# A change to a kernel

A Trainium2 kernel in Tile. Each change is traced through the code before it is run; then its result is given, and at the end why.

## The inputs

From the reference program:

~~~python
D_MODEL = 1024
BATCH = 1
SEQ = 256
DEPTH = 2
MIX_WIDTH = D_MODEL
N_HEADS = 8
QK_NOPE_DIM = 64
QK_ROPE_DIM = 32
V_HEAD_DIM = 64
Q_LORA_RANK = 384
KV_LORA_RANK = 256
ATTN_WIDTH = N_HEADS * V_HEAD_DIM
ROPE_THETA = 10000.0
Q_BLOCK = 128
CONV_WIDTH = MIX_WIDTH - ATTN_WIDTH
CONV_GROUPS = 8
CONV_K = 3
PROJ_SPLITS = (Q_LORA_RANK, KV_LORA_RANK, QK_ROPE_DIM, CONV_WIDTH, CONV_WIDTH, CONV_WIDTH)
PROJ_WIDTH = sum(PROJ_SPLITS)
D_FF = 2816
FFN_RESIDUAL = 0.5
N_MOD = 9
EPS = 1e-6
kernel_name = "hybrid_mla_shortconv_macaron_adaln"
_drawn_inputs = setup_inputs
def setup_inputs(seed: int = 0) -> dict:
    key = jax.random.key(seed)
    ks = iter(jax.random.split(key, 32))
    L, D = DEPTH, D_MODEL
    def nrm(shape, scale):
        return jax.random.normal(next(ks), shape, jnp.float32) * scale
    def gain(shape):
        return 1.0 + nrm(shape, 0.05)
    x = nrm((BATCH, SEQ, D), 1.0)
    c = nrm((BATCH, D), 1.0)
    offset = jax.random.randint(next(ks), (BATCH, 1), 0, 4096, dtype=jnp.int32)
    positions = offset + jnp.arange(SEQ, dtype=jnp.int32)[None, :]
    return {
        "x": x, "c": c, "positions": positions,
        "w_ada": nrm((L, D, N_MOD * D), 0.3 * D ** -0.5),
        "b_ada": nrm((L, N_MOD * D), 0.01),
        "ffn1_norm": gain((L, D)),
        "ffn1_w_gu": nrm((L, D, 2 * D_FF), D ** -0.5),
        "ffn1_w_down": nrm((L, D_FF, D), D_FF ** -0.5),
        "mix_norm": gain((L, D)),
        "w_in": nrm((L, D, PROJ_WIDTH), D ** -0.5),
        "q_a_norm": gain((L, Q_LORA_RANK)),
        "w_uq": nrm((L, Q_LORA_RANK, N_HEADS * (QK_NOPE_DIM + QK_ROPE_DIM)), Q_LORA_RANK ** -0.5),
        "kv_a_norm": gain((L, KV_LORA_RANK)),
        "w_ukv": nrm((L, KV_LORA_RANK, N_HEADS * (QK_NOPE_DIM + V_HEAD_DIM)), KV_LORA_RANK ** -0.5),
        "conv_w": nrm((L, CONV_K, CONV_WIDTH), CONV_K ** -0.5),
        "attn_out_norm": gain((L, ATTN_WIDTH)),
        "conv_out_norm": gain((L, CONV_WIDTH)),
        "w_o": nrm((L, MIX_WIDTH, D), MIX_WIDTH ** -0.5),
        "ffn2_norm": gain((L, D)),
        "ffn2_w_gu": nrm((L, D, 2 * D_FF), D ** -0.5),
        "ffn2_w_down": nrm((L, D_FF, D), D_FF ** -0.5),
        "final_norm": gain((D,)),
    }
def setup_inputs(seed=0):
    import zlib
    import numpy as np
    out = dict(_drawn_inputs(seed))
    spreads = {}
    factors = {'q_a_norm': 2.984, 'ffn2_norm': 2.702}
    for name, (base, spread) in spreads.items():
        noise = np.random.default_rng([zlib.crc32(name.encode()), seed]).standard_normal(out[name].shape)
        drawn = base * np.exp(spread * noise) if base else spread * noise
        out[name] = __import__('jax').numpy.asarray(drawn.astype(out[name].dtype))
    for name, factor in factors.items():
        out[name] = (out[name] * factor).astype(out[name].dtype)
    return out
~~~

## The kernel

This version passes the check below.

~~~python
import math
from contextlib import ExitStack
from fractions import Fraction
import numpy as np
import concourse.bass as bass
import concourse.tile as tile
from concourse import mybir
from concourse._compat import with_exitstack
F32 = mybir.dt.float32
F32R = mybir.dt.float32r
I32 = mybir.dt.int32
AF = mybir.ActivationFunctionType
ALU = mybir.AluOpType
AX = mybir.AxisListType
P = 128
L = 2
D = 1024
S = 256
KD = D // P
FF = 2816
NJ = FF // P
H = 8
QR = 384
KVR = 256
AW = 512
CW = 512
EPS = 1e-6
CH = 16 * P
NA = 72
SCALE = 96.0 ** -0.5
NEG = -1.0e30
ADA_ORDER = []
for _a, _b in ((1, 0), (2, None), (4, 3), (5, None), (7, 6), (8, None)):
    for _i in range(8):
        ADA_ORDER += [_a * 8 + _i] if _b is None else [_a * 8 + _i, _b * 8 + _i]
SM_L = NA + 8 * 3 + 3 + 2 + 12 + 4 + 4
C_MASK = 0
C_ID = 384
C_W = 512
O_FREQ = L * SM_L + 8
O_SGN = O_FREQ + 1
O_HPI = O_FREQ + 2
SM_W = O_FREQ + 3
INV_FREQ = [float.fromhex(v) for v in (
    "0x1.0000000000000p+0", "0x1.1feb340000000p-1", "0x1.43d1360000000p-2", "0x1.6c310e0000000p-3",
    "0x1.99999a0000000p-4", "0x1.ccab840000000p-5", "0x1.030dc60000000p-5", "0x1.235a720000000p-6",
    "0x1.47ae140000000p-7", "0x1.7089380000000p-8", "0x1.9e7c700000000p-9", "0x1.d22a500000000p-10",
    "0x1.0624de0000000p-10", "0x1.26d42c0000000p-11", "0x1.4b96c00000000p-12", "0x1.74eea60000000p-13")]
TWO_PI = 2 * Fraction("3.14159265358979323846264338327950288419716939937510582097494459")
MAGIC = 12582912.0
def _parts(value, lsbs):
    out = []
    rest = Fraction(value)
    for b in lsbs:
        q = Fraction(round(rest * 2 ** b), 2 ** b)
        out.append(float(q))
        rest -= q
    out.append(float(np.float32(float(rest))))
    return out
def _centred(value):
    v = Fraction(value)
    return v - round(v / TWO_PI) * TWO_PI
def _consts():
    c = np.zeros((P, C_W), np.float32)
    q = np.arange(P)[:, None]
    k = np.arange(P)[None, :]
    tri = np.where(k <= q, 0.0, NEG)
    c[:, 0:128] = tri
    c[:, 256:384] = tri
    c[:, C_ID:C_ID + P] = np.eye(P)
    return c
def _const_cols():
    r = np.arange(P)
    c = np.zeros((P, 3), np.float32)
    c[:, 0] = np.array(INV_FREQ, np.float32)[r % 16]
    c[:, 1] = np.where(r % 32 < 16, -1.0, 1.0)
    c[:, 2] = np.float32(math.pi / 2)
    return c
@with_exitstack
def trunk(ctx: ExitStack, tc, x_d, c_d, pos_d, small_d, cst_d, ada_d, gu1_d, dn1_d, win_d, up_d, wo_d, gu2_d, dn2_d, out_d):
    nc = tc.nc
    one = ctx.enter_context(tc.tile_pool(name="one", bufs=1))
    wp = ctx.enter_context(tc.tile_pool(name="wp", bufs=3))
    wk = ctx.enter_context(tc.tile_pool(name="wk", bufs=2))
    psp = ctx.enter_context(tc.tile_pool(name="psp", bufs=4, space=bass.MemoryType.PSUM))
    ctx.enter_context(tc.manual_schedule(engines={mybir.EngineType.PE, mybir.EngineType.SP, mybir.EngineType.Pool}))
    uid = [0]
    def nm(s):
        uid[0] += 1
        return f"{s}_{uid[0]}"
    def f32(ap):
        return ap.bitcast(F32)
    def ps_tile():
        return psp.tile([P, 2, 512], F32, tag="ps", name=nm("ps"))
    def work(shape, tag, bufs=2, dt=F32):
        return wk.tile(shape, dt, tag=tag, name=nm(tag), bufs=bufs)
    x = one.tile([P, KD, S], F32, name="x")
    cb = one.tile([P, D], F32, name="cb")
    small = one.tile([P, SM_W], F32, name="small")
    cst = one.tile([P, C_W], F32, name="cst")
    uH = one.tile([P, KD, S + 2], F32R, name="uH")
    uL = one.tile([P, KD, S], F32R, name="uL")
    ones = one.tile([P, P], F32, name="ones")
    tq = one.tile([P, S], F32, name="tq")
    tk = one.tile([P, S], F32, name="tk")
    pi = wk.tile([P, S], I32, tag="nt", name="pi", bufs=2)
    nc.sync.dma_start(pi, pos_d.partition_broadcast(P))
    nc.sync.dma_start(small, small_d)
    nc.sync.dma_start(x, x_d)
    nc.sync.dma_start(cb, c_d.partition_broadcast(P))
    nc.scalar.activation(cb, cb, AF.Silu)
    nc.gpsimd.memset(ones, 1.0)
    nc.gpsimd.memset(tq[0:64, :], 1.0)
    def sm(l, off, n=1):
        return small[:, l * SM_L + off:l * SM_L + off + n]
    O_N = {0: NA, 1: NA + 8, 2: NA + 16}
    O_QN, O_KVN, O_CW, O_AN, O_CN = NA + 24, NA + 27, NA + 29, NA + 41, NA + 45
    mods = [one.tile([P, NA], F32, name=f"mod{l}") for l in range(L)]
    order = [(l, t) for l in range(L) for t in ADA_ORDER]
    ada_pos = [0]
    ada_tiles = []
    def ada_load(upto):
        while len(ada_tiles) < min(upto, len(order) // 2):
            c = len(ada_tiles)
            a = wk.tile([P, 2, D], F32, tag="ada", name=nm("ada"), bufs=2)
            nc.sync.dma_start(a.rearrange("p a b -> p (a b)"), ada_d[order[2 * c][0], c % (NA // 2)])
            ada_tiles.append(a)
    def ada(n):
        for _ in range(n):
            i = ada_pos[0]
            if i >= len(order):
                break
            ada_pos[0] += 1
            l, t = order[i]
            ada_load(i // 2 + 1)
            a = ada_tiles[i // 2][:, i % 2, :]
            nc.vector.tensor_tensor_reduce(out=a, in0=a, in1=cb, scale=1.0, scalar=sm(l, t),
                                           op0=ALU.mult, op1=ALU.add, accum_out=mods[l][:, t:t + 1])
        ada_load(ada_pos[0] // 2 + 1)
    stream = []
    for l in range(L):
        stream += [(gu1_d[l, j], CH, 2) for j in range(NJ)]
        stream += [(dn1_d[l, j], CH, 2) for j in range(11)]
        up = [(up_d[l, :, CH + 768 * q:CH + 768 * (q + 1)], 768, 1) for q in range(4)]
        wi = [(win_d[l, j], CH, 2) for j in range(9)]
        stream += wi[0:4] + [(up_d[l, :, 0:CH], CH, 2)] + up[0:1] + wi[4:6] + up[1:2] + wi[6:9] + up[2:4]
        stream += [(wo_d[l, j], CH, 2) for j in range(4)]
        stream += [(gu2_d[l, j], CH, 2) for j in range(NJ)]
        stream += [(dn2_d[l, j], CH, 2) for j in range(11)]
    raws = []
    parts = []
    done = set()
    taken = [0]
    def fetch(upto):
        while len(raws) < min(upto, len(stream)):
            raw = wp.tile([P, CH], F32, tag="raw", name=nm("raw"), bufs=3)
            nc.sync.dma_start(raw[:, :stream[len(raws)][1]], stream[len(raws)][0])
            raws.append(raw)
    def split_next(limit):
        i = len(parts)
        if i >= min(limit, len(stream)) or (i >= 3 and i - 3 not in done):
            return None
        fetch(i + 1)
        n, cuts = stream[i][1], stream[i][2]
        hi = wp.tile([P, CH], F32R, tag="hi", name=nm("hi"), bufs=3)
        lo = wp.tile([P, CH], F32R, tag="lo", name=nm("lo"), bufs=3)
        raw = raws[i]
        parts.append((hi, lo))
        c = n // cuts
        zs = [slice(q * c, (q + 1) * c) for q in range(cuts)]
        def sub(z):
            nc.vector.tensor_tensor(lo[:, z], raw[:, z], f32(hi[:, z]), ALU.subtract)
        def hi_():
            for z in zs:
                nc.scalar.activation(hi[:, z], raw[:, z], AF.Copy)
        return [hi_] + [lambda z=z: sub(z) for z in zs]
    def chunk(ahead=2):
        i = taken[0]
        taken[0] += 1
        while True:
            t = split_next(i + 1 + ahead)
            if t is None:
                break
            for f in t:
                f()
        assert len(parts) > i
        return parts[i]
    def finish(i=None):
        done.add(taken[0] - 1 if i is None else i)
    def mm3(dst, w, t, aH, aL, first, last, ext=0):
        hi, lo = w
        n = S + ext
        wh = hi[:, t * P:(t + 1) * P]
        wl = lo[:, t * P:(t + 1) * P]
        nc.tensor.matmul(dst[:, :n], wh, aH[:, :n], start=first, stop=False, skip_group_check=True)
        nc.tensor.matmul(dst[:, :S], wh, aL, start=False, stop=False, skip_group_check=True)
        nc.tensor.matmul(dst[:, :n], wl, aH[:, :n], start=False, stop=last, skip_group_check=True)
    class Stat:
        def __init__(self, n):
            self.acc = None
            self.n = n
        def add(self, src):
            if self.acc is None:
                self.acc = work([P, S], "acc", 2)
                nc.scalar.activation(self.acc, src, AF.Square)
            else:
                sq = work([P, S], "sq", 2)
                nc.scalar.activation(sq, src, AF.Square)
                nc.vector.tensor_tensor(self.acc, self.acc, sq, ALU.add)
        def rstd(self, tag, bufs=1):
            ps = ps_tile()[:, 0, :S]
            nc.tensor.matmul(ps, ones, self.acc, start=True, stop=True)
            me = work([P, S], "rs_me", 1)
            nc.vector.tensor_scalar(me, ps, 1.0 / self.n, EPS, ALU.mult, ALU.add)
            y = work([P, S], "rs_y", 1)
            nc.scalar.activation(y, me, AF.Abs_reciprocal_sqrt)
            a = work([P, S], "rs_a", 1)
            nc.vector.scalar_tensor_tensor(a, y, -0.5, y, ALU.mult, ALU.mult)
            nc.vector.tensor_tensor(a, a, me, ALU.mult)
            r = work([P, S], tag, bufs)
            nc.vector.scalar_tensor_tensor(r, a, 1.5, y, ALU.add, ALU.mult)
            return r
    def split(dH, dL, src, scale=None):
        if scale is None:
            nc.scalar.activation(dH, src, AF.Copy)
            nc.vector.tensor_tensor(dL, src, f32(dH), ALU.subtract)
        else:
            nc.scalar.activation(dH, src, AF.Copy, scale=scale)
            nc.vector.scalar_tensor_tensor(dL, src, scale, f32(dH), ALU.mult, ALU.subtract)
    class Pre:
        def __init__(self, l, sub):
            self.l, self.sub = l, sub
            self.gs = work([P, 8], "gs", 2)
            self.stat = Stat(D)
        def shift(self, k, n=1):
            return mods[self.l][:, 3 * self.sub * 8 + k:3 * self.sub * 8 + k + n]
        def scales(self, k, n):
            m0 = (3 * self.sub + 1) * 8 + k
            nc.vector.scalar_tensor_tensor(self.gs[:, k:k + n], mods[self.l][:, m0:m0 + n], 1.0,
                                           sm(self.l, O_N[self.sub] + k, n), ALU.add, ALU.mult)
        def prepare(self):
            self.scales(0, KD)
            hcol = uH[:, :, S:S + 1].squeeze(2)
            lcol = uH[:, :, S + 1:S + 2].squeeze(2)
            nc.scalar.activation(hcol, self.shift(0, KD), AF.Copy)
            nc.vector.tensor_tensor(lcol, self.shift(0, KD), f32(hcol), ALU.subtract)
        def tile(self, k):
            split(uH[:, k, :S], uL[:, k, :], x[:, k, :], self.gs[:, k:k + 1])
            self.stat.add(x[:, k, :])
    def gate(l, sub, f):
        g = work([P, 8], "gate", 2)
        m0 = (3 * sub + 2) * 8
        nc.vector.tensor_scalar(g, mods[l][:, m0:m0 + 8], 1.0, f, ALU.add, ALU.mult)
        return g
    def ffn(l, sub, pre, nxt, n_gu, n_dn, first=False):
        with tc.manual_schedule(engines={mybir.EngineType.DVE, mybir.EngineType.Activation}):
            ffn_body(l, sub, pre, nxt, n_gu, n_dn, first)
    def run(fs):
        for f in fs or []:
            f()
    def ffn_body(l, sub, pre, nxt, n_gu, n_dn, first):
        def start(j, pg, pu, r):
            sg = work([P, S], "sg", 2)
            if first:
                nc.scalar.activation(sg, pg, AF.Silu)
                return lambda: nc.vector.tensor_tensor(sg, pu, sg, ALU.mult), sg
            b = work([P, 2], "gb", 2)
            nc.vector.tensor_reduce(b, pg[:, :, S:S + 2], AX.X, ALU.add)
            g2 = work([P, 2, S], "g2", 2)
            nc.vector.tensor_tensor(g2, pg[:, :, :S], r.unsqueeze(1).to_broadcast([P, 2, S]), ALU.mult)
            nc.scalar.activation(sg, g2[:, 0, :], AF.Silu, bias=b[:, 0:1])
            return (lambda: nc.vector.scalar_tensor_tensor(sg, g2[:, 1, :], b[:, 1:2], sg, ALU.add, ALU.mult)), sg
        def hi_act(j, sg):
            nc.scalar.activation(aH[:, j, :], sg, AF.Copy)
        def lo_act(j, sg):
            nc.vector.tensor_tensor(aL[:, j, :], sg, f32(aH[:, j, :]), ALU.subtract)
        def evac(e, n_ada, sp):
            sp = sp or [None, None, None]
            if sp[0]:
                sp[0]()
            if e is None:
                ada(n_ada)
                run([f for f in sp[1:] if f])
                return
            mul, sg = start(*e)
            ada(n_ada)
            run(sp[1:2] if sp[1] else [])
            mul()
            hi_act(e[0], sg)
            run(sp[2:3] if sp[2] else [])
            lo_act(e[0], sg)
        j0 = 0
        todo = []
        if first:
            ro = rope()
            run(ro[:16])
            ro = ro[16:]
            xr = one.tile([P, NJ, S], F32, tag="aL", name=nm("xr"))
            for k in range(KD):
                pre.stat.add(x[:, k, :])
            ada_load(1)
            fetch(1)
            r = pre.stat.rstd("r")
            for k in range(KD):
                nc.vector.tensor_tensor(xr[:, k, :], x[:, k, :], r, ALU.mult)
            pts = [ps_tile() for _ in range(4)]
            ada(2)
            for k in range(KD):
                pre.scales(k, 1)
                hf = work([P, S], "sg", 2)
                nc.vector.tensor_scalar(hf, xr[:, k, :], pre.gs[:, k:k + 1], pre.shift(k), ALU.mult, ALU.add)
                nc.scalar.activation(uH[:, k, :S], hf, AF.Copy)
                sp = split_next(k + 1)
                sp[0]()
                if k + 1 < KD:
                    ada_load(k + 2)
                    fetch(k + 2)
                    ada(1)
                nc.vector.tensor_tensor(uL[:, k, :], hf, f32(uH[:, k, :S]), ALU.subtract)
                run(sp[1:2])
                if k + 1 < KD:
                    ada(1)
                run(sp[2:])
                run(ro[:4])
                ro = ro[4:]
                w = chunk(0)
                for j in range(8):
                    for h in range(2):
                        mm3(pts[j // 2][:, h, (j % 2) * S:(j % 2 + 1) * S], w, 2 * j + h, uH[:, k, :], uL[:, k, :],
                            k == 0 and j % 2 == 0, k == KD - 1)
                finish()
            nc.sync.dma_start(cst, cst_d)
            j0 = 8
        aH = one.tile([P, NJ, S], F32R, tag="aH", name=nm("aH"))
        aL = one.tile([P, NJ, S], F32R, tag="aL", name=nm("aL"))
        if first:
            run(ro)
            run(split_next(taken[0] + 1))
            run(split_next(taken[0] + 2))
            for j in range(8):
                z = slice((j % 2) * S, (j % 2 + 1) * S)
                todo.append((j, pts[j // 2][:, 0, z], pts[j // 2][:, 1, z], None))
        r = None
        ada0 = ada_pos[0]
        for j in range(j0, NJ):
            w = chunk(0)
            fetch(taken[0] + 3)
            pt = ps_tile()
            for k in range(KD):
                for h in range(2):
                    mm3(pt[:, h, :], w, 2 * k + h, uH[:, k, :], uL[:, k, :], k == 0, k == KD - 1, 0 if first else 2)
            while len(todo) > 1:
                evac(todo.pop(0), 0, None)
            n = ada0 + n_gu * (j - j0 + 1) // (NJ - j0) - ada_pos[0]
            sp = split_next(taken[0] + 2)
            evac(todo.pop(0) if todo else None, n, sp)
            finish()
            if r is None and not first:
                r = pre.stat.rstd("r")
            todo.append((j, pt[:, 0, :S], pt[:, 1, :S], None) if first else (j, pt, None, r))
        ada0 = ada_pos[0]
        for m in range(KD):
            ps = ps_tile()[:, 0, :S]
            for k in range(NJ):
                t = m * NJ + k
                if t % 16 == 0:
                    w = chunk(0)
                    fetch(taken[0] + 3)
                    n = ada0 + n_dn * (t // 16 + 1) // 11 - ada_pos[0]
                    if todo:
                        evac(todo.pop(0), n, split_next(taken[0] + 2))
                    else:
                        run(split_next(taken[0] + 2))
                        ada(n)
                    if t == 0:
                        g = gate(l, sub, 0.5)
                        if nxt is not None:
                            nxt.prepare()
                mm3(ps, w, t % 16, aH[:, k, :], aL[:, k, :], k == 0, k == NJ - 1)
                if t % 16 == 15:
                    finish()
            nc.vector.scalar_tensor_tensor(x[:, m, :], ps, g[:, m:m + 1], x[:, m, :], ALU.mult, ALU.add)
            if nxt is not None:
                nxt.tile(m)
            else:
                fin.add(x[:, m, :])
    def mixer(l, pre, nxt):
        mf = one.tile([P, NJ, S], F32, tag="aH", name=nm("mf"))
        mr = one.tile([P, NJ, S], F32R, tag="aL", name=nm("mr"))
        ckv, cq, kp, conv, V, K = mf[:, 0:2], mf[:, 2:5], mf[:, 0], mf[:, 5:9], mf[:, 9:13], mf[:, 13:21]
        attn = mf[:, 0:4]
        ckvH, ckvL, cqH, cqL = mr[:, 0:2], mr[:, 2:4], mr[:, 4:7], mr[:, 7:10]
        atH, atL, cvH, cvL = mr[:, 0:4], mr[:, 10:14], mr[:, 14:18], mr[:, 18:22]
        Vv = V.rearrange("p a b -> p (a b)")
        ident = cst[:, C_ID:C_ID + P]
        st = {"r": None, "n": 0}
        def proj2():
            w = chunk()
            pt = ps_tile()
            for i in range(2):
                for k in range(KD):
                    mm3(pt[:, i, :], w, i * KD + k, uH[:, k, :], uL[:, k, :], k == 0, k == KD - 1, 2)
            finish()
            if st["r"] is None:
                st["r"] = pre.stat.rstd("r")
            b = work([P, 2], "pb", 4)
            nc.vector.tensor_reduce(b, pt[:, :, S:S + 2], AX.X, ALU.add)
            g2 = work([P, 2, S], "g2", 2)
            nc.vector.tensor_tensor(g2, pt[:, :, :S], st["r"].unsqueeze(1).to_broadcast([P, 2, S]), ALU.mult)
            return [(g2[:, i, :], b[:, i:i + 1]) for i in range(2)]
        def plain(dst, gb):
            nc.scalar.activation(dst, gb[0], AF.Identity, bias=gb[1])
        skv, sq_, scv, sat = Stat(KVR), Stat(QR), Stat(CW), Stat(AW)
        part = {}
        def conv_in(gb):
            i, s = divmod(st["n"], 3)
            st["n"] += 1
            if s == 0:
                part["c"] = work([P, S], "cc", 3)
                plain(part["c"], gb)
            elif s == 1:
                cp = work([P, S + 2], "cpad", 2)
                nc.gpsimd.memset(cp[:, 0:2], 0.0)
                nc.vector.scalar_tensor_tensor(cp[:, 2:], gb[0], gb[1], part["c"], ALU.add, ALU.mult)
                wc = [sm(l, O_CW + 4 * q + i) for q in range(3)]
                y = work([P, S], "cy", 2)
                nc.scalar.activation(y, cp[:, 0:S], AF.Copy, scale=wc[0])
                nc.vector.scalar_tensor_tensor(y, cp[:, 1:S + 1], wc[1], y, ALU.mult, ALU.add)
                nc.vector.scalar_tensor_tensor(y, cp[:, 2:S + 2], wc[2], y, ALU.mult, ALU.add)
                part["y"] = y
            else:
                nc.vector.scalar_tensor_tensor(conv[:, i, :], gb[0], gb[1], part["y"], ALU.add, ALU.mult)
                scv.add(conv[:, i, :])
        def conv2():
            for gb in proj2():
                conv_in(gb)
        def cq_in(i, gb):
            plain(cq[:, i, :], gb)
            sq_.add(cq[:, i, :])
            split(cqH[:, i, :], cqL[:, i, :], cq[:, i, :], sm(l, O_QN + i))
        for i, gb in enumerate(proj2()):
            plain(ckv[:, i, :], gb)
            skv.add(ckv[:, i, :])
        for i, gb in enumerate(proj2()):
            cq_in(i, gb)
        rkv = skv.rstd("rh", 2)
        gb = proj2()
        cq_in(2, gb[0])
        kp = work([P, S], "cv", 2)
        plain(kp, gb[1])
        kt = work([P, S], "cy", 2)
        nc.vector.tensor_tensor(kt[64:128, :], kp[0:64, :], tk[0:64, :], ALU.mult)
        nc.vector.tensor_tensor(kp[64:128, :], kp[64:128, :], tk[64:128, :], ALU.mult)
        nc.vector.tensor_tensor(kt[64:128, :], kt[64:128, :], kp[64:128, :], ALU.add)
        for i in range(2):
            n = work([P, S], "nt", 2)
            nc.vector.scalar_tensor_tensor(n, ckv[:, i, :], sm(l, O_KVN + i), rkv, ALU.mult, ALU.mult)
            split(ckvH[:, i, :], ckvL[:, i, :], n)
        nc.scalar.activation(K[64:128, :, :], kt[64:128, :].unsqueeze(1).to_broadcast([64, H, S]), AF.Copy)
        conv2()
        rq = sq_.rstd("rh", 2)
        tqr = work([P, S], "tqr", 1)
        nc.vector.tensor_tensor(tqr, tq, rq, ALU.mult)
        wu = chunk()
        pn = ps_tile()
        for i in range(4):
            dst = pn[:, i // 2, (i % 2) * S:(i % 2 + 1) * S]
            for k in range(2):
                mm3(dst, wu, 2 * i + k, ckvH[:, k, :], ckvL[:, k, :], k == 0, k == 1)
        for e in range(2):
            nc.scalar.activation(K[0:64, e::2, :], pn[64 * e:64 * e + 64].rearrange("p a (b s) -> p (a b) s", s=S), AF.Copy)
        pv = ps_tile()
        for tb in range(2):
            z = slice(tb * P, (tb + 1) * P)
            for k in range(2):
                vs = slice(1024 + k * 512, 1024 + (k + 1) * 512)
                nc.tensor.matmul(pv[:, tb, :], ckvH[:, k, z], wu[0][:, vs], start=(k == 0), stop=False)
                nc.tensor.matmul(pv[:, tb, :], ckvH[:, k, z], wu[1][:, vs], start=False, stop=False)
                nc.tensor.matmul(pv[:, tb, :], ckvL[:, k, z], wu[0][:, vs], start=False, stop=(k == 1))
        finish()
        nc.scalar.activation(Vv, pv.rearrange("p a b -> p (a b)"), AF.Copy)
        hd = [dict() for _ in range(H)]
        wq = [None]
        SL = (slice(0, 128), slice(128, 384))
        def q_part(h):
            if h % 2 == 0:
                wq[0] = (chunk(), taken[0] - 1)
            d = hd[h]
            d["ps"] = ps_tile()
            q = d["ps"][:, 1, :]
            for k in range(3):
                mm3(q, wq[0][0], (h % 2) * 3 + k, cqH[:, k, :], cqL[:, k, :], k == 0, k == 2)
            if h % 2 == 1:
                finish(wq[0][1])
            d["q"] = work([P, S], "qh", 2)
            nc.vector.tensor_tensor(d["q"], q[:, :S], tqr, ALU.mult)
        def s_part(h):
            d = hd[h]
            sc, q = d["ps"][:, 0, :], d["q"]
            nc.tensor.matmul(sc[:, SL[0]], q[:, 0:128], K[:, h, 0:128], start=True, stop=True)
            nc.tensor.matmul(sc[:, SL[1]], q[:, 128:256], K[:, h, :], start=True, stop=True, skip_group_check=True)
            e = d["e"] = work([P, 384], "e", 3)
            mx = work([P, 2], "mx", 2)
            ls = work([P, 2], "ls", 2)
            for b in range(2):
                nc.vector.tensor_tensor_reduce(out=e[:, SL[b]], in0=sc[:, SL[b]], in1=cst[:, C_MASK:C_MASK + 384][:, SL[b]],
                                               scale=SCALE, scalar=-3.0e38, op0=ALU.add, op1=ALU.max,
                                               accum_out=mx[:, b:b + 1])
            nc.vector.tensor_scalar(mx, mx, -1.0, None, ALU.mult)
            for b in range(2):
                nc.scalar.activation(e[:, SL[b]], e[:, SL[b]], AF.Exp, bias=mx[:, b:b + 1], accum_out=ls[:, b:b + 1])
            nc.vector.reciprocal(ls, ls)
            for b in range(2):
                nc.vector.tensor_scalar(e[:, SL[b]], e[:, SL[b]], ls[:, b:b + 1], None, ALU.mult)
        def t_part(h):
            d = hd[h]
            pt = d["ps"][:, 1, :]
            for b in range(3):
                nc.tensor.transpose(pt[:, b * P:(b + 1) * P], d["e"][:, b * P:(b + 1) * P], ident)
            d["pT"] = work([P, 384], "pT", 2)
            nc.scalar.activation(d["pT"], pt[:, 0:384], AF.Copy)
        def av_part(h):
            d = hd[h]
            o = (h % 2) * 64
            av = d["ps"][o:o + 64, 0, :]
            pT = d["pT"]
            nc.tensor.matmul(av[:, 0:256], Vv[:, h * 64:(h + 1) * 64], pT[:, 0:256], start=True, stop=False,
                             skip_group_check=True)
            nc.tensor.matmul(av[:, 128:256], Vv[:, 512 + h * 64:512 + (h + 1) * 64], pT[:, 256:384], start=False,
                             stop=True, skip_group_check=True)
            nc.scalar.activation(attn[o:o + 64, h // 2, :], av[:, :S], AF.Copy)
            if h % 2 == 1:
                sat.add(attn[:, h // 2, :])
        def head_norm(r_, src, off, dH, dL):
            for i in range(4):
                n = work([P, S], "nt", 2)
                nc.vector.scalar_tensor_tensor(n, src[:, i, :], sm(l, off + i), r_, ALU.mult, ALU.mult)
                split(dH[:, i, :], dL[:, i, :], n)
        acc = []
        wo = {}
        def wo_part(half, m, zH, zL):
            if not acc:
                acc.extend([ps_tile(), ps_tile()])
            if m % 4 == 0:
                wo["w"] = chunk()
            dst = acc[m // 4][:, (m % 4) // 2, (m % 2) * S:(m % 2 + 1) * S]
            for k in range(4):
                mm3(dst, wo["w"], (m % 4) * 4 + k, zH[:, k, :], zL[:, k, :],
                    half == 0 and k == 0 and m % 2 == 0, half == 1 and k == 3)
            if m % 4 == 3:
                finish()
            if half == 1 and m % 2 == 1:
                for q in (m - 1, m):
                    dst = acc[q // 4][:, (q % 4) // 2, (q % 2) * S:(q % 2 + 1) * S]
                    nc.vector.scalar_tensor_tensor(x[:, q, :], dst, g[:, q:q + 1], x[:, q, :], ALU.mult, ALU.add)
                    nxt.tile(q)
        q_part(0)
        conv2()
        s_part(0)
        q_part(1)
        conv2()
        t_part(0)
        s_part(1)
        q_part(2)
        av_part(0)
        conv2()
        t_part(1)
        s_part(2)
        q_part(3)
        av_part(1)
        conv2()
        conv2()
        t_part(2)
        s_part(3)
        q_part(4)
        av_part(2)
        s_part(4)
        q_part(5)
        t_part(3)
        rcv = scv.rstd("rh", 2)
        head_norm(rcv, conv, O_CN, cvH, cvL)
        s_part(5)
        av_part(3)
        q_part(6)
        t_part(4)
        s_part(6)
        av_part(4)
        q_part(7)
        t_part(5)
        s_part(7)
        av_part(5)
        g = gate(l, 1, 1.0)
        nxt.prepare()
        wo_part(0, 0, cvH, cvL)
        wo_part(0, 1, cvH, cvL)
        t_part(6)
        wo_part(0, 2, cvH, cvL)
        av_part(6)
        t_part(7)
        wo_part(0, 3, cvH, cvL)
        av_part(7)
        for m in range(4, KD):
            wo_part(0, m, cvH, cvL)
            if m == 5:
                rat = sat.rstd("rh", 2)
        head_norm(rat, attn, O_AN, atH, atL)
        for m in range(KD):
            wo_part(1, m, atH, atL)
    def rope():
        ops = []
        def do(f, *a):
            ops.append(lambda: f(*a))
        ts = nc.vector.tensor_scalar
        stt = nc.vector.scalar_tensor_tensor
        def w(tag, bufs):
            return work([P, S], tag, bufs)
        ang = w("cc", 3)
        do(nc.vector.tensor_copy, ang, pi)
        do(ts, ang, ang, small[:, O_FREQ:O_FREQ + 1], None, ALU.mult)
        def rnd(dst, src, f):
            do(ts, dst, src, f, MAGIC, ALU.mult, ALU.add)
            do(ts, dst, dst, MAGIC, None, ALU.subtract)
        def fma(dst, a, f, b):
            do(stt, dst, a, f, b, ALU.mult, ALU.add)
        k, n, r, tot = w("cc", 3), w("cv", 2), w("cv", 2), w("cy", 2)
        pp = _parts(TWO_PI, (9, 20))
        inv2pi = float(np.float32(float(1 / TWO_PI)))
        for i, e in enumerate((20, 9)):
            rnd(n, ang, 2.0 ** -e)
            fma(ang, n, -(2.0 ** e), ang)
            c = _centred(2 ** e)
            cp = _parts(c, (9, 20))
            rnd(k, n, float(np.float32(float(c / TWO_PI))))
            dst = tot if i == 0 else r
            do(ts, dst, n, cp[0], None, ALU.mult)
            fma(dst, k, -pp[0], dst)
            for q in range(1, 3):
                fma(dst, n, cp[q], dst)
                fma(dst, k, -pp[q], dst)
        do(nc.vector.tensor_tensor, tot, tot, r, ALU.add)
        qq = _parts(TWO_PI, (12, 27))
        def red(v):
            rnd(k, v, inv2pi)
            for q in qq:
                fma(v, k, -q, v)
        red(ang)
        do(nc.vector.tensor_tensor, tot, tot, ang, ALU.add)
        red(tot)
        do(ts, tot, tot, 3.1415925, -3.1415925, ALU.min, ALU.max)
        do(stt, ang, tot, -1.0, tot, ALU.mult, ALU.max)
        sgn = small[:, O_SGN:O_SGN + 1]
        hpi = small[:, O_HPI:O_HPI + 1]
        def sin(dst, src, z, bias, scale):
            ops.append(lambda: nc.scalar.activation(dst[z, :], src[z, :], AF.Sin, bias=bias, scale=scale))
        sin(tq, ang, slice(64, 96), hpi[64:96, :], -1.0)
        sin(tq, tot, slice(96, 128), 0.0, sgn[96:128, :])
        sin(tk, tot, slice(0, 64), 0.0, sgn[0:64, :])
        sin(tk, ang, slice(64, 128), hpi[64:128, :], -1.0)
        return ops
    fin = Stat(D)
    pre = Pre(0, 0)
    for l in range(L):
        p1, p2 = Pre(l, 1), Pre(l, 2)
        if l == 0:
            ffn(l, 0, pre, p1, 28, 20, first=True)
        else:
            ffn(l, 0, pre, p1, 22, 18)
        mixer(l, p1, p2)
        pre = Pre(l + 1, 0) if l + 1 < L else None
        if l == 0:
            ffn(l, 2, p2, pre, 23, 17)
        else:
            ffn(l, 2, p2, pre, 0, 0)
    r = fin.rstd("r")
    for m in range(KD):
        y = work([P, S], "cc", 3)
        nc.vector.scalar_tensor_tensor(y, x[:, m, :], small[:, L * SM_L + m:L * SM_L + m + 1], r, ALU.mult, ALU.mult)
        nc.sync.dma_start(out_d[:, m, :], y)
def _tiles(w):
    k, m = w.shape[-2:]
    w = w.reshape(w.shape[:-2] + (k // P, P, m // P, P))
    return np.swapaxes(w, -3, -2)
def _layout(a):
    g = {}
    g["x"] = np.ascontiguousarray(a["x"][0].T.reshape(KD, P, S).transpose(1, 0, 2))
    g["c"] = np.ascontiguousarray(a["c"][0])
    g["pos"] = np.ascontiguousarray(a["positions"][0])
    cols = []
    for l in range(L):
        for name in ("b_ada", "ffn1_norm", "mix_norm", "ffn2_norm", "q_a_norm", "kv_a_norm"):
            cols.append(a[name][l].reshape(-1, P).T)
        for j in range(3):
            cols.append(a["conv_w"][l, j].reshape(-1, P).T)
        for name in ("attn_out_norm", "conv_out_norm"):
            cols.append(a[name][l].reshape(-1, P).T)
    cols.append(a["final_norm"].reshape(-1, P).T)
    cols.append(_const_cols())
    g["small"] = np.ascontiguousarray(np.concatenate(cols, axis=1))
    g["cst"] = _consts()
    wt = a["w_ada"].transpose(0, 2, 1).reshape(L, NA, P, D)[:, ADA_ORDER]
    g["ada"] = np.ascontiguousarray(wt.reshape(L, NA // 2, 2, P, D).transpose(0, 1, 3, 2, 4).reshape(L, NA // 2, P, 2 * D))
    for f in (1, 2):
        t = _tiles(a[f"ffn{f}_w_gu"]).reshape(L, KD, 2, NJ, P, P)
        w = t.transpose(0, 3, 4, 1, 2, 5).reshape(L, NJ, P, CH)
        if f == 1:
            head = w[0, :8].reshape(8, P, 8, 2, P).transpose(2, 1, 0, 3, 4).reshape(1, 8, P, CH)
            w = np.concatenate([np.concatenate([head, w[:1, 8:]], axis=1), w[1:]], axis=0)
        g[f"gu{f}"] = np.ascontiguousarray(w)
        t = _tiles(a[f"ffn{f}_w_down"]).transpose(0, 2, 1, 3, 4).reshape(L, 11, 16, P, P)
        g[f"dn{f}"] = np.ascontiguousarray(t.transpose(0, 1, 3, 2, 4).reshape(L, 11, P, CH))
    w = a["w_in"]
    kv, kpe, q = w[:, :, QR:QR + KVR], w[:, :, QR + KVR:QR + KVR + 32], w[:, :, :QR]
    sw = np.concatenate([kpe[:, :, 16:], kpe[:, :, :16]], axis=2)
    parts = [kv, q, sw, sw, kpe, kpe]
    o = QR + KVR + 32
    for i in range(4):
        for s in (1, 2, 0):
            parts.append(w[:, :, o + s * CW + i * P:o + s * CW + (i + 1) * P])
    t = _tiles(np.concatenate(parts, axis=2))
    t = t.transpose(0, 2, 1, 3, 4).reshape(L, 9, 16, P, P)
    g["win"] = np.ascontiguousarray(t.transpose(0, 1, 3, 2, 4).reshape(L, 9, P, CH))
    uk = a["w_ukv"].reshape(L, 2, P, H, 128)
    nope = uk[..., :64].reshape(L, 2, P, 4, P).transpose(0, 2, 3, 1, 4).reshape(L, P, 1024)
    v = uk[..., 64:].reshape(L, 2, P, 512).transpose(0, 2, 1, 3).reshape(L, P, 1024)
    uq = a["w_uq"].reshape(L, 3, P, H, 96)
    uq = np.concatenate([uq, uq[..., 80:96], uq[..., 64:80]], axis=-1)
    uq = uq.transpose(0, 2, 3, 1, 4).reshape(L, P, 24 * P)
    g["up"] = np.ascontiguousarray(np.concatenate([nope, v, uq], axis=2))
    t = _tiles(a["w_o"]).reshape(L, 2, 4, KD, P, P)[:, ::-1]
    t = t.transpose(0, 1, 3, 2, 4, 5).reshape(L, 4, 16, P, P)
    g["wo"] = np.ascontiguousarray(t.transpose(0, 1, 3, 2, 4).reshape(L, 4, P, CH))
    return g
_INS = ("x", "c", "pos", "small", "cst", "ada", "gu1", "dn1", "win", "up", "wo", "gu2", "dn2")
def kernel(**inputs):
    import concourse.bacc as bacc
    from concourse.bass_utils import run_bass_kernel_spmd
    g = _layout({k: np.asarray(v) for k, v in inputs.items()})
    nc = bacc.Bacc("TRN2", target_bir_lowering=False, num_devices=1)
    arrays, args = {}, []
    for name in _INS:
        arrays[f"in_{name}"] = g[name]
        args.append(nc.dram_tensor(f"in_{name}", g[name].shape, mybir.dt.from_np(g[name].dtype), kind="ExternalInput").ap())
    out = nc.dram_tensor("out_0", (P, KD, S), F32, kind="ExternalOutput").ap()
    with tile.TileContext(nc) as tc:
        trunk(tc, *args, out)
    r = run_bass_kernel_spmd(nc, [arrays], core_ids=[0])
    y = r.results[0]["out_0"]
    return np.ascontiguousarray(y.transpose(1, 0, 2).reshape(D, S).T)[None]
~~~

## The check

Each version is built for the chip and then run in the instruction-level simulator with its race detector on. The run must end, and the outputs must be finite and agree with the reference within bounds. A version can fail by a data race, a semaphore race, a deadlock, NaN or inf, wrong values, a read of memory that it has not written, or a refusal by the build. The simulator fills memory that was never written with NaN and refuses most reads of bytes that still belong to an earlier tile. Tile gives a tile its slot at its first write; tiles of one tag take their slots in the order in which the code first writes them, while other ready work may be reordered; a deadlock over slots is found when the kernel is built.

## Change 1, to the kernel above

~~~diff
--- before.py
+++ after.py
@@ -72,8 +72,8 @@
 def _const_cols():
     r = np.arange(P)
     c = np.zeros((P, 3), np.float32)
-    c[:, 0] = np.array(INV_FREQ, np.float32)[r % 16]
-    c[:, 1] = np.where(r % 32 < 16, -1.0, 1.0)
+    c[:, 0] = np.array(INV_FREQ, np.float32)[r // 8]
+    c[:, 1] = -1.0
     c[:, 2] = np.float32(math.pi / 2)
     return c
 @with_exitstack
@@ -82,6 +82,7 @@
     one = ctx.enter_context(tc.tile_pool(name="one", bufs=1))
     wp = ctx.enter_context(tc.tile_pool(name="wp", bufs=3))
     wk = ctx.enter_context(tc.tile_pool(name="wk", bufs=2))
+    drp = ctx.enter_context(tc.tile_pool(name="drp", bufs=1, space=bass.MemoryType.DRAM))
     psp = ctx.enter_context(tc.tile_pool(name="psp", bufs=4, space=bass.MemoryType.PSUM))
     ctx.enter_context(tc.manual_schedule(engines={mybir.EngineType.PE, mybir.EngineType.SP, mybir.EngineType.Pool}))
     uid = [0]
@@ -103,12 +104,12 @@
     ones = one.tile([P, P], F32, name="ones")
     tq = one.tile([P, S], F32, name="tq")
     tk = one.tile([P, S], F32, name="tk")
-    pi = wk.tile([P, S], I32, tag="nt", name="pi", bufs=2)
-    nc.sync.dma_start(pi, pos_d.partition_broadcast(P))
+    pi = one.tile([P, 32], I32, name="pi")
+    nc.sync.dma_start(pi, pos_d)
     nc.sync.dma_start(small, small_d)
-    nc.sync.dma_start(x, x_d)
+    nc.sync.dma_start(x[:, 0:4, :], x_d[:, 0:4, :])
+    nc.sync.dma_start(x[:, 4:8, :], x_d[:, 4:8, :])
     nc.sync.dma_start(cb, c_d.partition_broadcast(P))
-    nc.scalar.activation(cb, cb, AF.Silu)
     nc.gpsimd.memset(ones, 1.0)
     nc.gpsimd.memset(tq[0:64, :], 1.0)
     def sm(l, off, n=1):
@@ -207,13 +208,15 @@
                 sq = work([P, S], "sq", 2)
                 nc.scalar.activation(sq, src, AF.Square)
                 nc.vector.tensor_tensor(self.acc, self.acc, sq, ALU.add)
-        def rstd(self, tag, bufs=1):
+        def rstd(self, tag, bufs=1, fill=None):
             ps = ps_tile()[:, 0, :S]
             nc.tensor.matmul(ps, ones, self.acc, start=True, stop=True)
             me = work([P, S], "rs_me", 1)
             nc.vector.tensor_scalar(me, ps, 1.0 / self.n, EPS, ALU.mult, ALU.add)
             y = work([P, S], "rs_y", 1)
             nc.scalar.activation(y, me, AF.Abs_reciprocal_sqrt)
+            if fill is not None:
+                fill()
             a = work([P, S], "rs_a", 1)
             nc.vector.scalar_tensor_tensor(a, y, -0.5, y, ALU.mult, ALU.mult)
             nc.vector.tensor_tensor(a, a, me, ALU.mult)
@@ -293,19 +296,19 @@
         todo = []
         if first:
             ro = rope()
-            run(ro[:16])
-            ro = ro[16:]
+            run(ro[:12])
+            ro = ro[12:]
             xr = one.tile([P, NJ, S], F32, tag="aL", name=nm("xr"))
             for k in range(KD):
                 pre.stat.add(x[:, k, :])
+            nc.scalar.activation(cb, cb, AF.Silu)
             ada_load(1)
             fetch(1)
-            r = pre.stat.rstd("r")
+            r = pre.stat.rstd("r", fill=lambda: ada(1))
+            pts = [ps_tile() for _ in range(4)]
+            ada(1)
             for k in range(KD):
                 nc.vector.tensor_tensor(xr[:, k, :], x[:, k, :], r, ALU.mult)
-            pts = [ps_tile() for _ in range(4)]
-            ada(2)
-            for k in range(KD):
                 pre.scales(k, 1)
                 hf = work([P, S], "sg", 2)
                 nc.vector.tensor_scalar(hf, xr[:, k, :], pre.gs[:, k:k + 1], pre.shift(k), ALU.mult, ALU.add)
@@ -321,8 +324,8 @@
                 if k + 1 < KD:
                     ada(1)
                 run(sp[2:])
-                run(ro[:4])
-                ro = ro[4:]
+                run(ro[:5])
+                ro = ro[5:]
                 w = chunk(0)
                 for j in range(8):
                     for h in range(2):
@@ -434,6 +437,8 @@
         def conv2():
             for gb in proj2():
                 conv_in(gb)
+            if l == 0:
+                ada(2)
         def cq_in(i, gb):
             plain(cq[:, i, :], gb)
             sq_.add(cq[:, i, :])
@@ -613,7 +618,7 @@
         ts = nc.vector.tensor_scalar
         stt = nc.vector.scalar_tensor_tensor
         def w(tag, bufs):
-            return work([P, S], tag, bufs)
+            return one.tile([P, 32], F32, name=nm("ro"))
         ang = w("cc", 3)
         do(nc.vector.tensor_copy, ang, pi)
         do(ts, ang, ang, small[:, O_FREQ:O_FREQ + 1], None, ALU.mult)
@@ -648,23 +653,28 @@
         red(tot)
         do(ts, tot, tot, 3.1415925, -3.1415925, ALU.min, ALU.max)
         do(stt, ang, tot, -1.0, tot, ALU.mult, ALU.max)
-        sgn = small[:, O_SGN:O_SGN + 1]
-        hpi = small[:, O_HPI:O_HPI + 1]
-        def sin(dst, src, z, bias, scale):
-            ops.append(lambda: nc.scalar.activation(dst[z, :], src[z, :], AF.Sin, bias=bias, scale=scale))
-        sin(tq, ang, slice(64, 96), hpi[64:96, :], -1.0)
-        sin(tq, tot, slice(96, 128), 0.0, sgn[96:128, :])
-        sin(tk, tot, slice(0, 64), 0.0, sgn[0:64, :])
-        sin(tk, ang, slice(64, 128), hpi[64:128, :], -1.0)
+        tr = one.tile([P, 3, 32], F32, name="tr")
+        sc = drp.tile([3, P, 32], F32, name="sc")
+        ops.append(lambda: nc.scalar.activation(tr[:, 0, :], ang, AF.Sin, bias=small[:, O_HPI:O_HPI + 1], scale=-1.0))
+        ops.append(lambda: nc.scalar.activation(tr[:, 1, :], tot, AF.Sin, scale=small[:, O_SGN:O_SGN + 1]))
+        ops.append(lambda: nc.scalar.activation(tr[:, 2, :], tot, AF.Sin))
+        def spread():
+            nc.gpsimd.dma_start(sc.rearrange("c p i -> p c i"), tr)
+            v = sc.rearrange("c (f b) i -> c f (b i)", b=8)
+            for q, t in enumerate((0, 0, 1, 2)):
+                nc.gpsimd.dma_start(tq[64 + 16 * q:80 + 16 * q, :], v[t])
+            for q, t in enumerate((1, 2, 1, 2, 0, 0, 0, 0)):
+                nc.gpsimd.dma_start(tk[16 * q:16 * q + 16, :], v[t])
+        ops.append(spread)
         return ops
     fin = Stat(D)
     pre = Pre(0, 0)
     for l in range(L):
         p1, p2 = Pre(l, 1), Pre(l, 2)
         if l == 0:
-            ffn(l, 0, pre, p1, 28, 20, first=True)
+            ffn(l, 0, pre, p1, 24, 15, first=True)
         else:
-            ffn(l, 0, pre, p1, 22, 18)
+            ffn(l, 0, pre, p1, 21, 17)
         mixer(l, p1, p2)
         pre = Pre(l + 1, 0) if l + 1 < L else None
         if l == 0:
@@ -684,7 +694,7 @@
     g = {}
     g["x"] = np.ascontiguousarray(a["x"][0].T.reshape(KD, P, S).transpose(1, 0, 2))
     g["c"] = np.ascontiguousarray(a["c"][0])
-    g["pos"] = np.ascontiguousarray(a["positions"][0])
+    g["pos"] = np.ascontiguousarray(np.broadcast_to(a["positions"][0].reshape(8, 32), (16, 8, 32)).reshape(P, 32))
     cols = []
     for l in range(L):
         for name in ("b_ada", "ffn1_norm", "mix_norm", "ffn2_norm", "q_a_norm", "kv_a_norm"):
~~~

### Trace

1. Hunks in order.
- `_const_cols`: frequency by `r // 8`, sign column constant -1.
- New DRAM pool `drp`.
- `pi` becomes `[P, 32]` in `one`, off tag "nt"; the `x` load is split in two; the Silu on `cb` is removed here.
- `rstd` gains a `fill` hook.
- First ffn: `ro[:12]` up front; Silu on `cb` moved; `ada(2)` becomes the fill plus `ada(1)`; `xr` joins the k loop; `ro[:5]` per trip.
- `conv2` adds `ada(2)` for l == 0.
- Rope tiles become `[P, 32]` in `one`.
- Three Sin into `tr`, a bounce through DRAM `sc`, twelve gpsimd DMAs into `tq`, `tk`.
- ada counts 28,20 become 24,15; 22,18 become 21,17.
- Host `pos` becomes `[128, 32]`.

2. Rope layout. Partition p = 8f + b holds positions 32b..32b+31 and `INV_FREQ[f]`. `tr` holds cos, -sin, +sin. `sc[c, p, i]` viewed as `c f (b i)` gives `v[t]` of shape [16, 256], row f, column 32b + i, which is the token. Old `tq`: rows 64:96 cos, 96:112 -sin, 112:128 +sin; new (0,0,1,2) matches. Old `tk`: rows 0:64 alternate -sin, +sin by 16, rows 64:128 cos; new (1,2,1,2,0,0,0,0) matches. The values are the same.

3. Legality and order of the bounce. All DMAs are fp32 to fp32 between SBUF and DRAM, and every SBUF side keeps partitions in dim 0. The Trainium skill, "DMA: Bandwidth & Descriptors", warns that one queue does not order a DMA reading what an earlier DMA wrote. `sc` is a pool tile, `sc = drp.tile([3, P, 32], F32, name="sc")`, so Tile places the wait between its write and its twelve reads. `tq[0:64]` keeps its memset and is disjoint from the DMA rows. Each rope tile has its own name through `nm("ro")`, so five slots of 128 bytes; growth is small.

4. Rope op count. Copy and multiply: 2. Each of two loop trips: 2+1+2+1+1+4 = 11, so 22. Then add 1, `red` 5, add 1, `red` 5, clamp 1, abs 1, three Sin, `spread`: 42 in total. 12 run up front, 30 remain, five per trip: trips 0 to 5 consume them, and trips 6, 7 run empty lists. All are emitted before the mixer reads `tq`, `tk`.

5. Silu and `cb`. `nc.scalar.activation(cb, cb, AF.Silu)` is written before `rstd`, whose fill holds the first read of `cb`. `ada_load(1)` precedes it as well. Fill plus `ada(1)` give order positions 0 and 1, columns 8 and 0, which trip 0 reads in `pre.scales(0, 1)` and `pre.shift(0)`. Trips 0 to 6 add two each: `ada_pos` is 16 after the loop, as before. `xr[:, k, :]` is written at the head of trip k and read in the same trip. This closes.

6. Position ranges per layer in `ADA_ORDER`: 0-15 scale and shift of sub 0, 16-23 gate 0 (columns 16-23), 24-39 scale and shift of sub 1, 40-47 gate 1, 48-63 sub 2, 64-71 gate 2. Layer 1 adds 72.

7. Layer 0, ffn 0, with 24 and 15. The gu loop ends at j = 21 with `ada0 + 24*14//14` = 40. At t == 0 the dn loop adds 15//11 = 1, giving 41. `gate(0, 0)` needs 24 and `p1.prepare()` needs 40: met. The dn loop ends at 40 + 15 = 55.

8. Mixer 0. `conv2` is called once before `rq`, then after `q_part(0)`, `q_part(1)`, `av_part(0)`, and twice after `av_part(1)`: six calls, matching nine `win` chunks less three. 55 + 12 = 67. `gate(0, 1)` needs 48 and `p2.prepare()` needs 64, both after the last `conv2`: met.

9. Layer 0, ffn 2, with 23 and 17. The gu loop ends at 90; t == 0 gives 91. Gate 2 needs 72, `Pre(1, 0).prepare()` needs 72 + 16 = 88: met. The dn loop ends at 90 + 17 = 107.

10. Layer 1, ffn 0, with 21 and 17. The gu loop ends at 128; t == 0 gives 129. The gate needs 96, `p1.prepare()` needs 112: met. The dn loop ends at a target of 145; `order` has 144 entries and `ada` breaks at `i >= len(order)`. Mixer 1 needs 120 and 136, the last gate needs 144. Every `mods` column is written before it is read. In the old code the same sum gives 64, 104, 144, consistent with the constant.

11. Could `ada(2)` inside the mixer close a slot cycle? Tag "ada" has two slots. Entering the mixer at position 55, chunk 27 is loaded and half consumed. `ada(2)` takes 55 (chunk 27) and 56 (`ada_load(29)` loads chunk 28, slot of 26, already read); the tail `ada_load(57//2 + 1)` adds nothing. Next call: 57, then 58 loads chunk 29 into the slot of chunk 27, whose readers were emitted earlier. SP is in written order, so each load waits only on DVE reduces written before it. Those reduces need `cb`, `small` and an earlier ada DMA, and allocate no tile. In the mixer DVE is not pinned, so it may move them, but they depend on no later SP, PE or Pool instruction. The last call leaves position 67, chunk 33 half read; ffn 2 continues from it. No cycle forms.

12. Pool order. Pool is pinned to written order: two memsets, the thirteen `spread` DMAs in trip 5, then the `cpad` memsets of the mixer. The first DMA waits on three ACT Sin, which wait on DVE rope ops written earlier; nothing in ffn 0 waits on Pool except `ones`, written first. Removing rope from tags "cc", "cv", "cy", "nt" only frees slots. The fill sits between the write of `y` and its DVE read, and takes no "rs_" slot. PSUM: the `rstd` tile is released once `me` is written, before the fourth `pts` tile needs it, and that write precedes the k loop on DVE.

13. Operands. `AF.Sin` with a full 128-partition bias or scale column is the earlier form on whole tiles; the two calls without bias use the default. The clamp to ±3.1415925 is unchanged. The two `x` DMAs cover k 0:4 and 4:8 in full. `pos_d` is [128, 32] int32, the shape of `pi`.

14. Weighing. No unwritten read, value change or cycle was found. The riskiest new access is the read of `sc` by the twelve DMAs after its write on the same queue; it is closed by `sc` being a tile of `drp`, which Tile tracks. The ada budget is closed by the target of 145 against 144. The version should pass.

Verdict before the run: it passes the check (chance of passing: 82 in 100).

### Result

The version passed the check.

## Why change 1 passed

A near version read memory that it had not written, or went out of bounds:

~~~text
RuntimeError: Attempt to read data for sbuf tensor mod0_88 (id: 16) accessed memory that's partially uninitialized
~~~

From that version to this one:

~~~diff
--- before.py
+++ after.py
@@ -673,5 +673,5 @@
         p1, p2 = Pre(l, 1), Pre(l, 2)
         if l == 0:
-            ffn(l, 0, pre, p1, 22, 17, first=True)
+            ffn(l, 0, pre, p1, 24, 15, first=True)
         else:
             ffn(l, 0, pre, p1, 21, 17)
~~~

The tightest place is the `ada` budget in layer 0's first ffn. The rule comes from the code: `ada` writes one `mods` column per position of `ADA_ORDER`, and the write must be written before the read. `nxt.prepare()` at `t == 0` of the down loop reads columns 24 to 39 of `mods[0]`, positions 24 to 39, so `ada_pos` must be 40 by then.

`ffn(l, 0, pre, p1, 24, 15, first=True)` keeps this right. The k loop leaves 16, the gate-up loop ends at 16 + 24 = 40, and `t == 0` adds 15 // 11 = 1, giving 41.

The near version passes 22, 17: 16 + 22 = 38, plus 17 // 11 = 1, giving 39. Position 39, column 31, the last shift of sub 1, is still unwritten. `self.shift(0, KD)` covers columns 24 to 31, which fits "partially uninitialized" on `mod0_88`. The reader is likely `nc.scalar.activation(hcol, self.shift(0, KD), AF.Copy)`; the message names no instruction. The same `prepare` lines stand in the passing kernel, protected by the 24.

Both versions leave this ffn at 55, so the split between the two loops decides the case, not the total. Neither version was shown on a chip: not run.

The trace in hindsight. Step 7 decided it: 41 against 40 at `p1.prepare()`.

Step 14 is false in "closed by the target of 145 against 144": 22 + 17 = 24 + 15 = 39, so the near version also reaches 145 and fails. The guard is 41 against 40.

Step 11 is false in "waits only on DVE reduces": each load also queues behind earlier `fetch` DMAs on SP, which wait for "raw" slots freed by work written earlier; no cycle follows.

Step 3 rested on Tile tracking the DRAM tile `sc`, and step 13 on an unprinted default bias. The pass settles both, and the slot question, for the build and simulator only.

To carry over. When a change redistributes a producer that is paced by counts across loops, as with `ada`, run the counter to each reader's point in written order and compare it with the last position that reader needs. A correct total does not show that an intermediate read is covered.
